# A change to a kernel

A Trainium2 kernel in raw Bass. Each change is traced through the code before it is run; then its result is given, and at the end why.

## The inputs

From the reference program:

~~~python
D_MODEL = 2048
BATCH = 1
SEQ = 512
DEPTH = 1
D_MIX = D_MODEL
WIDTH_A = D_MIX // 2
WIDTH_B = D_MIX - WIDTH_A
CHUNK = 128
HEADS_A = 8
DH_A = WIDTH_A // HEADS_A
HEADS_B = 16
DH_B = WIDTH_B // HEADS_B
Q_BLOCK = 128
EPS = 1e-6
SPLIT_SIZES = (WIDTH_A, WIDTH_A, WIDTH_A, WIDTH_B, WIDTH_B, WIDTH_B, WIDTH_B, HEADS_B)
D_IN = sum(SPLIT_SIZES)
DEPTH_2 = 2
GRID_W = 64
CTX_LEN = 256
GLA_HEADS = 4
GLA_DK = 256
GLA_DV = 256
GLA_KEY_W = GLA_HEADS * GLA_DK
GLA_VAL_W = GLA_HEADS * GLA_DV
GLA_GATE_RANK = 16
GLA_TAU = 16.0
GLA_CHUNK = 64
CONV_W = D_MODEL // 2
CONV_K = 3
POOL_W = D_MODEL
POOL_WINDOWS = (2, 4, 8, 16)
POOL_GROUP = POOL_W // len(POOL_WINDOWS)
E_SIZES = (GLA_KEY_W, GLA_VAL_W, GLA_GATE_RANK, GLA_GATE_RANK, GLA_KEY_W, GLA_VAL_W,
           CONV_W, CONV_W, CONV_W, CONV_W)
E_IN = sum(E_SIZES)
E_STATE_COLS = GLA_KEY_W + GLA_VAL_W + 2 * GLA_GATE_RANK
E_MIX = GLA_VAL_W + CONV_W
O_IN = 2 * POOL_W
LN_EPS = 1e-5
_drawn_inputs = setup_inputs
def setup_inputs(seed=0):
    out = dict(first_inputs(seed))
    for name, value in second_inputs(seed + 1).items():
        if name != "x":
            out[name + "_2"] = value
    return out
def setup_inputs(seed=0):
    import zlib
    import numpy as np
    out = dict(_drawn_inputs(seed))
    spreads = {}
    factors = {'b_ada': 4.917,
     'ln_v_b': 8.0,
     'ctx_2': 8.0,
     'c_ctx_2': 8.0,
     'b_ada_2': 6.424,
     'w_gate_f_2': 8.0,
     'b_gate_f_2': 8.0,
     'w_gate_b_2': 8.0,
     'b_gate_b_2': 8.0,
     'gla_norm_w_2': 47.913,
     'pool_scale_2': 46.305}
    for name, (base, spread) in spreads.items():
        noise = np.random.default_rng([zlib.crc32(name.encode()), seed]).standard_normal(out[name].shape)
        drawn = base * np.exp(spread * noise) if base else spread * noise
        out[name] = jnp.asarray(drawn.astype(out[name].dtype))
    for name, factor in factors.items():
        out[name] = (out[name] * factor).astype(out[name].dtype)
    return out
~~~

## The kernel

This version passes the check below. Parts that the changes do not touch are left out, as marked.

~~~python
import numpy as np
import concourse.bass as bass
from concourse import mybir
P = 128
D = 2048
S = 512
SC = 256
KT = D // P
GC = 512
NT = S // P
NTC = SC // P
EPS, LN_EPS = 1e-6, 1e-5
ALPHA = float(np.float32(4.0 ** 0.25))
TAU = 16.0
HEADS_A, HEADS_B, DH_B = 8, 16, 64
GLA_HEADS, DK = 4, 256
GRID_R, GRID_W = 8, 64
LEVELS = (64, 32, 16, 8, 4, 2, 1)
RING = 4
RAW = 4
NEG = -1.0e30
B1, E_IN = "w_in", "w_in_e_2"
def plan():
    g = []
    def add(name, w, col, n, mode, operand, kt=KT, tile0=0, tok=S, width=GC):
        for i in range(n):
            g.append(dict(name=name, i=i, n=n, w=w, col=col + GC * i, width=width, mode=mode,
                          operand=operand, kt=kt, tile0=tile0 + 4 * i if kt < KT else 0, tok=tok, part=None))
# ... lines 29 to 35 left out
    add("gb", B1, 6144, 2, "T", 0)
    add("wo1", "w_out", 0, 4, "T", 1)
    add("cr", E_IN, 2048, 1, "T", 2, tok=SC, width=P)
    add("ck", E_IN, 0, 2, "N", 2, tok=SC)
# ... lines 40 to 43 left out
    add("ev", E_IN, 1024, 2, "N", 3)
    add("beside", E_IN, 4128, 2 * GLA_HEADS, "T", 3)
    add("egb", E_IN, 3104, 2, "T", 3)
    add("wo2", "w_out_e_2", 0, 4, "T", 4)
    add("xp", "w_in_o_2", 0, 4, "T", 5)
    add("gt", "w_in_o_2", 2048, 4, "T", 5)
    for i in range(4):
        g.append(dict(name="pool", i=i, n=4, w=f"w_pool_2.{i}", col=0, width=GC, mode="T", operand=6,
                      kt=4, tile0=4 * i, tok=S, part=None))
    add("wo3", "w_out_o_2", 0, 4, "T", 7)
# ... lines 54 to 60 left out
    part = 8
    for start, count in ((first["va"], 8), (first["gb"], 5), (first["ck"], 1), (first["r"], 6),
                         (first["egb"] + 1, 8)):
        for j in range(count):
            g[start + j]["part"] = part
            part += 1
    return g, first, total
GROUPS, FIRST, CHUNKS = plan()
DVE_EVAC = ("wo1", "wo2", "wo3", "xp", "pool")
N_START = 8
VEC = {}
# ... lines 72 to 76 left out
NVEC = _at
T_ENTER, T_LOGIT, T_DIAGONAL = 2, 4, 3
T_LEVEL = [2 if n == len(LEVELS) else 1 for n in range(2 * len(LEVELS))]
T_CROSS, T_TAKEN, T_OUT = 5, 1, 2
T_HEAD = T_ENTER + T_LOGIT + T_DIAGONAL
assert T_HEAD + sum(T_LEVEL) + T_CROSS + T_TAKEN + T_OUT == 2 * KT
def first_use(operand):
    return next(n for n, x in enumerate(GROUPS) if x["operand"] == operand)
def early(n):
    if n and GROUPS[n - 1]["operand"] == GROUPS[n]["operand"] or GROUPS[n]["name"] == "cr":
        return 0
    return min(GROUPS[n]["kt"], KT - 4)
def attention_first(k):
    return FIRST[("ua", "ga")[k]]
def level_tiles(n):
    return T_HEAD + sum(T_LEVEL[:n + 1]) if n >= 0 else T_HEAD + n + 1
N_CONST = 7 * P + S
TMP = 0
AT_X_TOK, AT_START, AT_WS_RAW = 0, 8192, 16384
AT_VA, AT_K, AT_V, AT_WST, AT_BS, AT_F, AT_FQ = 2048, 6144, 10240, 14336, 15360, 16384, 16896
AT_NEGF, AT_LOGIT, AT_PT, AT_OTOK, AT_QST, AT_KST = 2048, 3072, 4096, 5120, 14336, 15360
AT_XRES, AT_SQ, AT_RSTD, AT_SUM = 2048, 4096, 8192, 12544
AT_CTOK, AT_KC, AT_VC, AT_RC, AT_WGC = 8704, 8704, 10752, 12800, 13056
AT_LAC, AT_TC, AT_STO = 0, 4096, 13056
AT_RT, AT_WG, AT_VE, AT_ST, AT_VH, AT_G, AT_E, AT_M, AT_AM, AT_R, AT_QB = (
    2048, 2560, 3072, 7168, 8192, 9216, 10240, 11264, 13312, 15360, 15872)
AT_CONV, CONV_SLOTS = 3072, 7
AT_ROWS, AT_GATE = 2048, 4352
AT_OUT = 8704
ARENA = 17408
class Build:
    def __init__(self, nc, A, out):
        self.nc, self.A, self.out = nc, A, out
        f32, f32r, u8 = mybir.dt.float32, mybir.dt.float32r, mybir.dt.uint8
        def sb(name, shape, dt=f32):
            return nc.alloc_sbuf_tensor(name, shape, dt)
# ... lines 113 to 115 left out
        self.w_raw = sb("w_raw", [P, RAW, 2, GC])
        self.w_hi = sb("w_hi", [P, RING, GC], f32r)
        self.w_lo = sb("w_lo", [P, RING, GC], f32r)
        self.a_raw = sb("a_raw", [P, 2, 2, GC])
        self.acc = sb("acc", [P, 2, 2, GC])
        self.const = sb("const", [P, N_CONST])
        self.masks = sb("masks", [P, 2 * len(LEVELS), P], u8)
        self.vec = sb("vec", [P, NVEC])
        self.mod = sb("mod", [P, 144 + 32])
# ... lines 125 to 127 left out
        self.ps = nc.alloc_psum_tensor("ps", [P, 8, GC], f32)
# ... lines 129 to 134 left out
        self.x_sp = nc.dram_tensor("x_spill", (P, KT, S), f32, kind="Internal").ap()
        self.f_sp = nc.dram_tensor("f_spill", (HEADS_B, S), f32, kind="Internal").ap()
        self.s_sp = nc.dram_tensor("state_spill", (P, GLA_HEADS, 4 * DK), f32, kind="Internal").ap()
        self.c_sp = nc.dram_tensor("conv_spill", (P, 2 * GLA_HEADS, 4 * S), f32, kind="Internal").ap()
        self.sems = {}
        self.bank_free = [self.sem("even_banks_free"), self.sem("odd_banks_free")]
        self.w_in = [self.sem(f"weights_in_{i}") for i in range(RAW)]
        self.a_in = [self.sem(f"modulation_in_{i}") for i in range(2)]
        self.start_in = [self.sem(f"start_in_{i}") for i in range(8)]
    def at(self, word, *shape):
        n = 1
        for k in shape:
            n *= k
        assert word + n <= ARENA, (word, shape)
        v = self.arena[:, word:word + n]
        if len(shape) == 2:
            v = v.rearrange("p (a b) -> p a b", a=shape[0])
        if len(shape) == 3:
            v = v.rearrange("p (a b c) -> p a b c", a=shape[0], b=shape[1])
        return v
    def sem(self, name):
        if name not in self.sems:
            self.sems[name] = self.nc.alloc_semaphore(name)
        return self.sems[name]
    def weight(self, g):
        name, _, part = g["w"].partition(".")
        w = self.A[name]
        w = w[0, int(part)] if part else w[0]
        return w.rearrange("(k p) n -> p k n", p=P)
def ordinal(n):
    return sum(x["part"] is not None for x in GROUPS[:n])
def ctx_part(part):
    return 12 <= part < 20
TMP_USERS = ("ua", "ga", "gb", "egb")
def tmp_uses(n):
    return sum(x["name"] in TMP_USERS for x in GROUPS[:n])
def sync_program(B, sp):
    A, sem, at = B.A, B.sem, B.at
    rows = B.Y[:, 15, :].rearrange("p (r c) -> p r c", c=P)
    loads = 0
    def vector(name, src):
        nonlocal loads
        k, n = VEC[name], src.shape[0]
        while n:
            r, q = divmod(k, P)
            m = min(n, P - q)
            sp.dma_start(rows[q:q + m, r, :], src[0:m, :]).then_inc(sem("rows_in"), 16)
            loads += 1
            k, n = k + m, n - m
            src = src[m:, :] if n else src
    cut = lambda a: a.rearrange("(k p) -> k p", p=P)
    vector("c", cut(A["c"][0]))
    vector("c2", cut(A["c_2"][0]))
    vector("cc", cut(A["c_ctx_2"]))
    vector("norm_g", cut(A["norm_g"][0]))
    vector("final_g", cut(A["final_g"]))
    vector("b_ada", cut(A["b_ada"][0]))
    VEC["b_ada_2"] = VEC["b_ada"] + 48
    vector("b_ada_2", A["b_ada_2"].rearrange("l (k p) -> (l k) p", p=P))
    vector("ln_g", A["ln_g_2"].rearrange("l (k p) -> (l k) p", p=P))
    vector("ln_b", A["ln_b_2"].rearrange("l (k p) -> (l k) p", p=P))
    vector("gla_w", cut(A["gla_norm_w_2"][0]))
    vector("conv", A["conv_w_2"][0].rearrange("t (k p) -> (t k) p", p=P))
    vector("pool_s", cut(A["pool_scale_2"][0]))
    assert loads == N_ROW_LOADS, loads
    sp.dma_start(B.const[:, :], A["const"]).then_inc(sem("const_in"), 16)
    ring = at(AT_START, 8, 1024)
    w_ada = A["w_ada"][0].rearrange("(k p) n -> p k n", p=P)
    for n in range(64):
        pair, kt = divmod(n, KT)
        if n >= 8:
            sp.wait_ge(sem("acc_step"), start_step(n - 8))
        sp.dma_start(ring[:, n % 8, :], w_ada[:, kt, pair * 1024:(pair + 1) * 1024]).then_inc(B.start_in[n % 8], 16)
        if n == 7:
            sp.dma_start(at(AT_X_TOK, NT, D), A["x"][0].rearrange("(n p) d -> p n d", p=P)).then_inc(sem("x_in"), 16)
            sp.dma_start(at(AT_WS_RAW, HEADS_A, P), A["w_s"][0].rearrange("h t s -> t h s")).then_inc(sem("ws_in"), 16)
            sp.dma_start(B.bf[96:112, :], A["b_f"].rearrange("o h -> h o")).then_inc(sem("bf_in"), 16)
            sp.dma_start(B.a_raw[:, :, :, :].rearrange("p a b c -> p (a b c)")[:, 0:2 * len(LEVELS) * P],
                         A["masks"]).then_inc(sem("masks_in"), 16)
    sp.wait_ge(sem("x_turned"), KT)
    sp.dma_start(B.x_sp, B.Y[:, :, :]).then_inc(sem("spilled"), 16)
    def spill_stream(m):
        sp.wait_ge(sem("scaled"), 4 * (m + 1))
        sp.dma_start(B.x_sp, B.Y[:, :, :]).then_inc(sem("spilled"), 16)
    def weights(n, m, r=0):
        g = GROUPS[n]
        slot = (g["kc"] // 2 + m) % RAW
        if g["kc"] + 2 * m >= 2 * RAW:
            sp.wait_ge(sem("lo_done"), r * 8 + (g["kc"] + 2 * m - 2 * RAW + 2))
        tiles = slice(2 * m, 2 * m + 2) if isinstance(r, int) else bass.ds(r * 8 + 2 * m, 2)
        sp.dma_start(B.w_raw[:, slot, :, 0:g["width"]],
                     B.weight(g)[:, tiles, g["col"]:g["col"] + g["width"]]).then_inc(B.w_in[slot], 16)
    def modulation(n, m):
        part, o = GROUPS[n]["part"], ordinal(n)
        if part is None:
            return
        src = A["w_ada"][0] if part < 12 else A["w_ada_2"][(part - 12) // 12]
        src = src.rearrange("(k p) n -> p k n", p=P)
        c = part % 12 * GC
        if o or m >= 2:
            sp.wait_ge(sem("part_tile"), KT * o + 2 * m - 2)
        sp.dma_start(B.a_raw[:, m % 2, :, :], src[:, 2 * m:2 * m + 2, c:c + GC]).then_inc(B.a_in[m % 2], 16)
    def stream(n, middle=None):
        pairs = GROUPS[n]["kt"] // 2
        before = n and GROUPS[n - 1]["part"] is not None
        if GROUPS[n]["part"] is None and not before and not middle and pairs == 8 and GROUPS[n]["name"] != "egb":
            with sp.Fori(0, 2) as r:
                for m in range(4):
                    weights(n, m, r)
            return
        for m in range(pairs):
            weights(n, m)
            if GROUPS[n]["name"] == "egb":
                conv_loads(GROUPS[n]["i"], m)
            if m < LAG and before and not (middle and m == 2):
                modulation(n - 1, 8 - LAG + m)
            if middle and m == 1:
                if before:
                    modulation(n - 1, 7)
                middle()
            if m >= LAG:
                modulation(n, m - LAG)
    def residual(n):
        i = GROUPS[n]["i"]
        if i == 0:
            if GROUPS[n]["name"] == "wo2":
                sp.wait_ge(sem("conv_done"), 8)
            sp.wait_ge(sem("spilled"), 16 * (1 + ("wo1", "wo2", "wo3").index(GROUPS[n]["name"])))
            sp.wait_ge(B.bank_free[(n - 1) % 2], (n - 1) // 2 + 1)
        else:
            sp.wait_ge(B.bank_free[(n - 1) % 2], (n - 1) // 2 + 1)
        sp.dma_start(at(AT_XRES, 4, S), B.x_sp[:, 4 * i:4 * i + 4, :]).then_inc(sem("residual_in"), 16)
    def attention_turn(r, k):
        g = GROUPS[attention_first(k)]
        def f_row(q, h):
            sp.wait_ge(sem("logits"), r * 16 + (32 * k + 8 * q + 4 * h + 4))
            sp.dma_start(at(AT_NEGF, 2, S)[:, h, :],
                         B.f_sp[bass.ds(r * 4 + (8 * k + 2 * q + h), 1), :].to_broadcast([P, S]))\
                .then_inc(B.sem(f"f_row_in_{h}"), 16)
        for m in range(KT // 2):
            slot = (g["kc"] // 2 + m) % RAW
            sp.wait_ge(sem("lo_done"), r * 16 + (g["kc"] + 2 * m - 2 * RAW + 2))
            sp.dma_start(B.w_raw[:, slot, :, :],
                         B.weight(g)[:, 2 * m:2 * m + 2, bass.ds(r * GC + g["col"], GC)]).then_inc(B.w_in[slot], 16)
            if m in (2, 4):
                f_row(0, m // 2 - 1)
            if m in (6, 7):
                f_row(1, m - 6)
    def state_stores():
        spill_stream(1)
        sp.wait_ge(sem("states_out"), 1)
        sp.dma_start(B.s_sp.rearrange("p h w -> p (h w)"), at(AT_STO, 1, 4096)[:, 0, :]).then_inc(sem("states_spilled"), 16)
    def head_loads(i):
        at_int = isinstance(i, int)
        gate_weights(B, sp, at(AT_WG, 2, DK), slice(0, DK) if at_int else bass.ds(i * DK, DK), sem("head_in"))
        sp.dma_start(at(AT_ST, 1, 4 * DK)[:, 0, :], B.s_sp[:, i, :] if at_int else
                     B.s_sp[:, bass.ds(i, 1), :].rearrange("p o w -> p (o w)")).then_inc(sem("head_in"), 16)
    def beside_store(k, i):
        sp.wait_ge(sem("beside_left"), i * 8 + (4 * k + 8))
        rows = B.c_sp[:, 2 * i + k, :] if isinstance(i, int) else \
            B.c_sp[:, bass.ds(i * 2 + k, 1), :].rearrange("p o w -> p (o w)")
        sp.dma_start(rows, B.a_raw[:, :, :, :].rearrange("p a b c -> p (a b c)")).then_inc(sem("beside_stored"), 16)
    def head_turn(i):
        g = GROUPS[FIRST["beside"]]
        for m in range(KT):
            slot = (g["kc"] // 2 + m) % RAW
            sp.wait_ge(sem("lo_done"), i * 32 + (g["kc"] + 2 * m - 2 * RAW + 2))
# ... lines 302 to 305 left out
            if m == 1 and isinstance(i, int):
                state_in()
            if m == 3 and not isinstance(i, int):
                sp.wait_ge(sem("o_mm"), i)
                head_loads(i)
            if m == 5 and not isinstance(i, int):
                beside_store(1, i - 1)
            if m == 12:
                beside_store(0, i)
    def state_in():
        sp.wait_ge(sem("states_spilled"), 16)
        sp.wait_ge(sem("gates_cleared"), 2)
        head_loads(0)
    def conv_loads(i, m):
        if i == 0 and m == 3:
            sp.wait_ge(sem("heads_done"), GLA_HEADS + 1)
            beside_store(1, GLA_HEADS - 1)
            sp.wait_ge(sem("beside_stored"), 16 * (2 * GLA_HEADS + 1))
        j = m - 3 if i == 0 else m + 5
        if 0 <= j < 8:
            if j >= CONV_SLOTS:
                sp.wait_ge(sem("conv_done"), j - CONV_SLOTS + 1)
            src = B.c_sp.rearrange("p (v h) (t s) -> p v (h t) s", v=4, t=4)
            sp.dma_start(at(AT_CONV, CONV_SLOTS, 4, S)[:, j % CONV_SLOTS, :, :], src[:, :, j, :])\
                .then_inc(B.sem(f"conv_in_{j}"), 16)
    middles = {FIRST["r"]: state_stores}
    sp.wait_ge(sem("masks_made"), 1)
    sp.wait_ge(sem("acc_step"), start_step(63))
    sp.dma_start(at(AT_BS, 1, HEADS_A * P)[:, 0, :],
                 A["b_s"].rearrange("o h t -> o (h t)").to_broadcast([P, HEADS_A * P])).then_inc(sem("bs_in"), 16)
    names = [x["name"] for x in GROUPS]
    for n, name in enumerate(names):
        g = GROUPS[n]
        if name == "beside":
            if g["i"] == 0:
                head_turn(0)
                with sp.Fori(1, GLA_HEADS) as i:
                    head_turn(i)
            continue
        if name in ("ua", "ga"):
            if g["i"] == 0:
                with sp.Fori(0, 2) as r:
                    attention_turn(r, name == "ga")
            continue
        stream(n, middles.get(n))
        if name == "xp" and g["i"] == 0:
            spill_stream(2)
        if name == "va" and g["i"] == 1:
            sp.wait_ge(sem("op_tile"), KT)
            for r, v in enumerate(("ln_v_g", "ln_v_b")):
                sp.dma_start(at(TMP, 2, 1024)[:, r, :], A[v].to_broadcast([P, 1024])).then_inc(sem("ln_rows_in"), 16)
        if name == "q" and g["i"] == 0:
            sp.wait_ge(sem("f_summed"), 1)
            sp.dma_start(B.f_sp, B.arena[96:112, AT_F:AT_F + S]).then_inc(sem("f_spilled"), 16)
            sp.wait_ge(sem("f_spilled"), 16)
            for b in range(NT):
                sp.dma_start(at(AT_FQ, NT, HEADS_B)[:, b, :],
                             B.f_sp[:, b * P:(b + 1) * P].rearrange("h p -> p h")).then_inc(sem("f_cols_in"), 16)
        if name in ("wo1", "wo2", "wo3"):
            residual(n)
        if name == "wo1" and g["i"] == 3:
            sp.dma_start(at(AT_CTOK, NTC, D), A["ctx_2"][0].rearrange("(n p) d -> p n d", p=P)).then_inc(sem("ctx_in"), 16)
        if name == "cr":
            sp.wait_ge(sem("gates_cleared"), 1)
            gate_weights(B, sp, at(AT_WGC, 2, 1024), slice(0, 1024), sem("ctx_gates_in"))
    for t in range(NT):
        sp.wait_ge(sem("out_rows"), t + 1)
        sp.dma_start(B.out[0, t * P:(t + 1) * P, :], at(AT_OUT, 2, D)[:, t % 2, :]).then_inc(sem(f"out_done_{t % 2}"), 16)
    for k in range(2):
        sp.wait_ge(sem(f"out_done_{k}"), 16 * NT // 2)
def gate_weights(B, sp, dst, cols, signal):
    for d, (w, b) in enumerate((("w_gate_f_2", "b_gate_f_2"), ("w_gate_b_2", "b_gate_b_2"))):
        sp.dma_start(dst[16 * d:16 * d + 16, d, :], B.A[w][0][:, cols]).then_inc(signal, 16)
        sp.dma_start(dst[32:33, d, :], B.A[b][0:1, cols]).then_inc(signal, 16)
N_ROW_LOADS = 12
LAG = 3
def start_step(n):
    pair, kt = divmod(n, KT)
    return 34 * pair + 2 + 2 * (kt + 1)
def pool_program(B, pool):
    nc, sem, at = B.nc, B.sem, B.at
    n = FIRST["wo1"]
    pool.wait_ge(B.bank_free[n % 2], n // 2 + 1)
    nc.gpsimd.memset(at(AT_WGC, 1, 2048)[0:33, 0, :], 0.0)
    nc.gpsimd.drain()
    nc.gpsimd.memset(B.arena[32:33, AT_RC:AT_RC + SC], 1.0)
    nc.gpsimd.drain()
    nc.gpsimd.memset(B.small[0:1, 95:96], 0.0).then_inc(sem("gates_cleared"), 1)
    pool.wait_ge(sem("states_out"), 1)
    nc.gpsimd.memset(at(AT_WG, 1, 512)[0:33, 0, :], 0.0)
    nc.gpsimd.drain()
    nc.gpsimd.memset(B.arena[32:33, AT_RT:AT_RT + S], 1.0)
    nc.gpsimd.drain()
    nc.gpsimd.memset(B.small[0:1, 95:96], 0.0).then_inc(sem("gates_cleared"), 1)
def scalar_program(B, act):
    nc, sem, at, ps, Y = B.nc, B.sem, B.at, B.ps, B.Y
    ACT = mybir.ActivationFunctionType
    f32 = mybir.dt.float32
    Act = nc.scalar.activation
    def high_tile(c, width):
        raw, fill = c // 2 % RAW, c // (2 * RAW)
        if c % 2 == 0:
            act.wait_ge(B.w_in[raw], 16 * (fill + 1))
        if c >= RING:
            act.wait_ge(sem("w_used"), c - RING + 1)
        Act(B.w_hi[:, c % RING, 0:width], B.w_raw[:, raw, c % 2, 0:width], ACT.Copy).then_inc(sem("hi_done"), 1)
    def step(n, t):
        c, k, width = GROUPS[n]["kc"], GROUPS[n]["kt"], GROUPS[n]["width"]
        after = GROUPS[n + 1]["width"] if n + 1 < len(GROUPS) else 0
        if t < k - 4:
            high_tile(c + 4 + t, width)
        elif after:
            high_tile(c + 4 + t, after)
    def ahead(n):
        c, k, width = GROUPS[n]["kc"], GROUPS[n]["kt"], GROUPS[n]["width"]
        after = GROUPS[n + 1]["width"] if n + 1 < len(GROUPS) else 0
        if k == KT and after == width and not early(n):
            with act.Fori(0, 2) as r:
                for t in range(c + 4, c + 12):
                    raw = t // 2 % RAW
                    if t % 2 == 0:
                        act.wait_ge(B.w_in[raw], r * 16 + 16 * (t // (2 * RAW) + 1))
                    act.wait_ge(sem("w_used"), r * 8 + (t - RING + 1))
                    Act(B.w_hi[:, t % RING, 0:width], B.w_raw[:, raw, t % 2, 0:width],
                        ACT.Copy).then_inc(sem("hi_done"), 1)
        else:
            for t in range(early(n), k):
                step(n, t)
    def conv_ahead(n):
        for t in range(KT):
            high_tile(GROUPS[n]["kc"] + 4 + t, GC)
            for j in range(8):
                if CONV_AT[j] == (GROUPS[n]["i"], t):
                    act.wait_ge(sem(f"conv_in_{j}"), 16)
                    x = at(AT_CONV, CONV_SLOTS, 4, S)[:, j % CONV_SLOTS, 3, :]
                    Act(x, x, ACT.Silu).then_inc(sem("conv_gate"), 1)
    def split_hi(operand, src, tok=S, tiles=KT, ready=None):
        if operand:
            last = max(x["kc"] + x["kt"] for x in GROUPS if x["operand"] == operand - 1)
            act.wait_ge(sem("w_used"), last)
        for t in range(tiles):
            Act(B.op_hi[:, t, 0:tok], src(t), ACT.Copy).then_inc(sem("op_high"), 1)
            if 4 <= t < 4 + early(first_use(operand)):
                step(first_use(operand), t - 4)
    def from_mod(operand, tok=S, m=None):
        def src(t):
            if m is not None and t % 4 == 0 and t < 12:
                gains(m, t // 4 + 1)
            act.wait_ge(sem("modulated"), modulated(operand) + t + 1)
            return at(TMP, 4, S)[:, t % 4, 0:tok]
        split_hi(operand, src, tok)
    def from_y(operand, first=0, tiles=KT):
        def src(t):
            return Y[:, t, :]
        split_hi(operand, src)
    def norm(m, chunks=4):
        sqr = at(AT_SQ, 2, 2048)
        for j in range(4):
            if m >= 2:
                act.wait_ge(sem("centred"), 4 * (m - 2) + j + 1)
            elif m == 1:
                n = FIRST["wo1"] + j
                act.wait_ge(B.bank_free[n % 2], n // 2 + 1)
            if m == 0:
# ... lines 470 to 485 left out
    def gains(m, j):
        gain = VEC["norm_g"] if m == 0 else VEC["final_g"] if m == 1 else VEC["ln_g"] + 16 * (m - 2)
        act.wait_ge(sem("normed"), 4 * m + j + 1)
        for t in range(4 * j, 4 * j + 4):
            scale = B.vec[:, gain + t:gain + t + 1]
            if m < 2:
                last = Act(Y[:, t, :], Y[:, t, :], ACT.Copy, scale=scale)
            else:
                b = VEC["ln_b"] + 16 * (m - 2) + t
                last = Act(Y[:, t, :], Y[:, t, :], ACT.Identity, scale=scale, bias=B.vec[:, b:b + 1])
        last.then_inc(sem("scaled"), 1)
# ... lines 497 to 505 left out
    for n, g in enumerate(GROUPS):
        name, i = g["name"], g["i"]
        if name == "beside":
            if i == 0:
                gla_scalar(B, act)
            continue
        if name in ("ua", "ga"):
            if i == 0:
                attention_scalar(B, act, name == "ga")
            continue
        if name == "egb":
            conv_ahead(n)
        else:
            ahead(n)
        bank = 4 * (n % 2)
        free = B.bank_free[n % 2]
        if name not in DVE_EVAC:
            act.wait_ge(sem("w_used"), g["kc"] + g["kt"])
        banks = ps[:, bank:bank + 4, :]
# ... lines 525 to 553 left out
        if name == "gb" and i == 1:
            act.wait_ge(sem("mixer_out"), 1)
            from_y(1)
        if name == "wo1" and i == 3:
            from_mod(2, SC)
        if name == "cr":
# ... lines 560 to 577 left out
        if name == "gt":
            Act(at(AT_GATE, KT, S)[:, 4 * i:4 * i + 4, :], banks, ACT.Silu).then_inc(free, 1)
            if i == 3:
                act.wait_ge(sem("pooled"), 4)
                from_y(6)
        if name == "egb" and i == 1:
            act.wait_ge(sem("mixer_out"), 2)
            from_y(4)
        if name == "wo2" and i == 3:
            norm(2, 1)
            from_mod(5, m=2)
        if name == "pool" and i == 3:
            act.wait_ge(sem("mixer_out"), 3)
            from_y(7)
# ... lines 592 to 600 left out
CONV_AT = [(0, 9), (0, 12), (0, 15), (1, 1), (1, 4), (1, 7), (1, 10), (1, 13)]
MOD_OPERANDS = {0: 0, 2: 16, 3: 32, 5: 48}
def modulated(operand):
    return MOD_OPERANDS[operand]
def attention_scalar(B, act, k):
    nc, sem, at, ps, Y = B.nc, B.sem, B.at, B.ps, B.Y
    ACT = mybir.ActivationFunctionType
    Act = nc.scalar.activation
    logit, p_t = at(AT_LOGIT, 2, S), at(AT_PT, 2, S)
    kc = GROUPS[attention_first(k)]["kc"]
    if not k:
        act.sem_inc(sem("p_taken"), 1)
        act.sem_inc(sem("gate_left"), 4)
    with act.Fori(0, 2) as i:
        made = 4
        def high_to(tiles):
            nonlocal made
            while made < tiles:
                c = kc + made
                if c % 2 == 0:
                    act.wait_ge(B.w_in[c // 2 % RAW], i * 32 + 16 * (c // (2 * RAW) + 1))
                act.wait_ge(sem("w_used"), i * 16 + (c - RING + 1))
                Act(B.w_hi[:, c % RING, :], B.w_raw[:, c // 2 % RAW, c % 2, :], ACT.Copy).then_inc(sem("hi_done"), 1)
                made += 1
# ... lines 625 to 651 left out
def pair_out(B, act, i, k, q):
    act.wait_ge(B.sem("o_turned"), i * 2 + (4 * k + q + 3))
    act.sem_inc(B.sem("scalar_passed"), 1)
    B.nc.scalar.activation(B.Y[:, bass.ds(i * 2 + (4 * k + q + 8), 1), :], B.ps[:, 6:7, :],
                           mybir.ActivationFunctionType.Copy).then_inc(B.sem("o_taken"), 1)
def context_scalar(B, act):
    nc, sem, at, ps = B.nc, B.sem, B.at, B.ps
    ACT = mybir.ActivationFunctionType
# ... lines 660 to 672 left out
def gla_scalar(B, act):
    nc, sem, at, ps, Y = B.nc, B.sem, B.at, B.ps, B.Y
    ACT = mybir.ActivationFunctionType
# ... lines 676 to 678 left out
    tot = B.small[:, 0:16]
    first = FIRST["beside"]
    kc = GROUPS[first]["kc"]
    nc.scalar.drain()
    act.sem_inc(sem("beside_left"), 4)
    act.sem_inc(sem("beside_stored"), 16)
    act.wait_ge(sem("part_tile"), KT * ordinal(first))
    with act.Fori(0, GLA_HEADS) as i:
        made = 4
        def high_to(tiles):
            nonlocal made
            while made < tiles:
                c = kc + made
                if c % 2 == 0:
                    act.wait_ge(B.w_in[c // 2 % RAW], i * 64 + 16 * (c // (2 * RAW) + 1))
                act.wait_ge(sem("w_used"), i * 32 + (c - RING + 1))
                Act(B.w_hi[:, c % RING, :], B.w_raw[:, c // 2 % RAW, c % 2, :], ACT.Copy).then_inc(sem("hi_done"), 1)
                made += 1
        def leave(k):
            act.wait_ge(sem("w_used"), i * 32 + (kc + KT * (k + 1)))
            act.wait_ge(sem("beside_stored"), i * 32 + 16 * (k + 1))
            out = B.a_raw[:, :, :, :].rearrange("p a b c -> p (a b) c")
            for b in range(4):
                Act(out[:, b, :], ps[:, b, :], ACT.Copy).then_inc(sem("beside_left"), 1)
# ... lines 703 to 717 left out
        Act(B.small[:, 16:32], tot, ACT.Exp, scale=1.0 / TAU).then_inc(sem("block_decays"), 1)
        for n in range(2 * len(LEVELS)):
            h, d = LEVELS[n // 2], n % 2
            act.wait_ge(sem("distances"), i * 14 + n + 1)
# ... lines 722 to 750 left out
        Act(at(AT_R, 1, S), at(AT_R, 1, S), ACT.Exp, scale=-0.5).then_inc(sem("o_deviation"), 1)
        high_to(36)
    nc.scalar.drain().then_inc(B.bank_free[(FIRST["egb"] - 1) % 2], GLA_HEADS)
    nc.scalar.drain().then_inc(B.bank_free[FIRST["egb"] % 2], GLA_HEADS)
def tensor_program(B, pe):
    nc, sem, at, ps, Y = B.nc, B.sem, B.at, B.ps, B.Y
    f32 = mybir.dt.float32
    mm = nc.tensor.matmul
    def turn(out, src, rows=P):
        return nc.tensor.transpose(out, src, B.ident[0:rows, 0:rows])
    def reduce_parts(parity, out):
        for v in range(2):
            for j in range(4):
                last = mm(out[:, 4 * v + j:4 * v + j + 1], B.acc[:, parity, v, j * P:(j + 1) * P], B.ones[:, 0:1],
                          start=True, stop=True)
        return last
    def tile_products(g, n, slot, t, taken=None, left=None):
        bank = 4 * (n % 2)
# ... lines 769 to 771 left out
        if g["mode"] == "T":
            w, tok = g["width"], g["tok"]
            for j in range((w + P - 1) // P):
                m = min(P, w - j * P)
                if left:
                    left(j)
                if j == 3 and taken is not None:
                    pe.wait_ge(sem("part_taken"), taken)
                dst = ps[0:m, bank + j, 0:tok]
# ... lines 781 to 784 left out
        else:
            for j in range(g["tok"] // P):
                if j == 3 and taken is not None:
                    pe.wait_ge(sem("part_taken"), taken)
                dst = ps[:, bank + j, :]
# ... lines 790 to 792 left out
                last = mm(dst, B.op_hi[:, k, rows], lo, start=False, stop=last_t)
        return last
    def group(n, r=None):
        g = GROUPS[n]
        c = lambda v, per: v if r is None else r * per + v
        if n >= 2:
            pe.wait_ge(B.bank_free[n % 2], c(n // 2, 1))
        pending = n >= 2 and GROUPS[n - 2]["part"] is not None
        taken = c(ordinal(n - 1), 2) if pending else None
        hook = n >= 1 and GROUPS[n - 1]["part"] is not None
        for t in range(g["kt"]):
            pe.wait_ge(sem("lo_done"), c(g["kc"] + t + 1, 32))
            pe.wait_ge(sem("op_tile"), KT * g["operand"] + g["tile0"] + t + 1)
            tile_products(g, n, (g["kc"] + t) % RING, t, taken if t == 0 else None).then_inc(sem("w_used"), 1)
            if hook and t == 5:
                o = ordinal(n)
                pe.wait_ge(sem("part_tile"), c(KT * o, 2 * KT))
                pe.wait_ge(B.bank_free[(n - 1) % 2], c((n - 1) // 2 + 1, 1))
                reduce_parts((o - 1) % 2, ps[:, 4 * ((n + 1) % 2) + 3, :]).then_inc(sem("part_summed"), 1)
    def norm_sums(m):
        if m >= 2:
            name = ("wo2", "wo3")[m - 2]
            for n in (FIRST[name] + 2, FIRST[name] + 3):
                pe.wait_ge(B.bank_free[n % 2], n // 2 + 1)
            pe.wait_ge(sem("tiles_added"), m - 1)
            for t in range(2):
                last = mm(ps[:, 3, :], B.ones, at(AT_SUM, 2, S)[:, t, :], start=t == 0, stop=t == 1)
            last.then_inc(sem("summed"), 1)
    def norm_squares(m):
        sqr = at(AT_SQ, 2, 4, S)
        for j in range(4):
            pe.wait_ge(sem("squared"), 4 * m + j + 1)
            for t in range(4):
                last = mm(ps[:, 7, :], B.ones, sqr[:, j % 2, t, :], start=j + t == 0, stop=j + t == 6)
            last.then_inc(sem("squares_summed"), 1)
# ... lines 828 to 847 left out
    for p in range(4):
        pe.wait_ge(sem("acc_step"), 34 * (p + 1))
        reduce_parts(p % 2, ps[:, 0, 8 * p:8 * p + 8]).then_inc(sem("start_summed"), 1)
    def run(first, pairs):
        beside = lambda n: [GROUPS[k]["part"] is not None for k in (n - 2, n - 1, n)]
        assert all(beside(first + 2 * k) == beside(first) for k in range(pairs))
        if pairs == 1:
            group(first)
            group(first + 1)
        else:
            with pe.Fori(0, pairs) as r:
                group(first, r)
                group(first + 1, r)
    F = FIRST
# ... lines 862 to 868 left out
    run(F["gb"], 1)
    run(F["wo1"], 1)
    run(F["wo1"] + 2, 1)
    pe.wait_ge(sem("ctx_in"), 16)
    c_tok = at(AT_CTOK, NTC, D)
# ... lines 874 to 891 left out
    gla_tensor(B, pe, tile_products)
    run(F["egb"], 1)
    run(F["wo2"], 1)
    run(F["wo2"] + 2, 1)
# ... lines 896 to 901 left out
    for i in range(4):
        group(F["pool"] + i)
    run(F["wo3"], 2)
    norm_sums(3)
# ... lines 906 to 915 left out
def mixer_tensor(B, pe):
    nc, sem, at, ps, Y = B.nc, B.sem, B.at, B.ps, B.Y
    mm = nc.tensor.matmul
    for n in (FIRST["v"], FIRST["v"] + 1):
        pe.wait_ge(B.bank_free[n % 2], n // 2 + 1)
    pe.wait_ge(sem("part_taken"), ordinal(FIRST["v"] + 1))
    pe.wait_ge(sem("value_normed"), 2)
    pe.wait_ge(sem("ws_masked"), 1)
# ... lines 924 to 934 left out
    nc, sem, at, ps = B.nc, B.sem, B.at, B.ps
# ... lines 936 to 940 left out
        def tile(t):
            pe.wait_ge(sem("lo_done"), i * 16 + (g["kc"] + t + 1))
            def left(bank):
                pe.wait_ge(sem("gate_left"), i * 4 + (8 * k + bank + 1))
            tile_products(g, 0, (g["kc"] + t) % RING, t, left=left if t == 0 else None).then_inc(sem("w_used"), 1)
        def turn_outputs(q):
            pe.wait_ge(sem("o_scaled"), i * 16 + (32 * k + 8 * q + 10))
            for b in range(NT):
                last = nc.tensor.transpose(ps[:, 6, b * P:(b + 1) * P], o_tok[:, q, b, :], B.ident)
            last.then_inc(sem("o_turned"), 1)
# ... lines 951 to 983 left out
def context_tensor(B, pe):
    nc, sem, at, ps = B.nc, B.sem, B.at, B.ps
    mm = nc.tensor.matmul
    for n in (FIRST["cv"], FIRST["cv"] + 1):
        pe.wait_ge(B.bank_free[n % 2], n // 2 + 1)
    pe.wait_ge(sem("part_taken"), ordinal(FIRST["ck"] + 1))
    pe.wait_ge(sem("ctx_gates_in"), 64)
    pe.wait_ge(sem("normed"), 8)
# ... lines 992 to 1000 left out
    for d in range(2):
        for t in range(NTC):
            for c in range(2):
                bank = 4 * d + 2 * t + c
                tri = (B.tri_gt, B.tri_lt)[d]
                other = t == d
                mm(ps[:, bank, :], tri, la[:, bank, :], start=True, stop=not other)
                last = mm(ps[:, bank, :], B.ones, la[:, 4 * d + 2 * (1 - t) + c, :], start=False, stop=True) if other else last
    nc.tensor.drain().then_inc(sem("ctx_sums"), 1)
    pe.wait_ge(sem("ctx_keys"), 1)
    keys, vc = at(AT_TC, 2, 2, 1024), at(AT_VC, NTC, 1024)
    for h in range(GLA_HEADS):
        for d in range(2):
            for a in range(2):
# ... lines 1015 to 1019 left out
def gla_tensor(B, pe, tile_products):
    nc, sem, at, ps = B.nc, B.sem, B.at, B.ps
# ... lines 1022 to 1025 left out
    primed = at(AT_G, 4, 2, P)
    for n in (FIRST["ev"], FIRST["ev"] + 1):
        pe.wait_ge(B.bank_free[n % 2], n // 2 + 1)
    pe.wait_ge(sem("part_taken"), ordinal(FIRST["ev"] + 1))
    kc = GROUPS[FIRST["beside"]]["kc"]
    with pe.Fori(0, GLA_HEADS) as i:
        used = 0
        def tiles(count):
            nonlocal used
            for _ in range(count):
                k, t = divmod(used, KT)
                g = GROUPS[FIRST["beside"] + k]
                pe.wait_ge(sem("lo_done"), i * 32 + (kc + used + 1))
                def left(bank):
                    pe.wait_ge(sem("beside_left"), i * 8 + (4 * k + bank + 1))
                tile_products(g, 0, (kc + used) % RING, t, left=left if t == 0 else None).then_inc(sem("w_used"), 1)
                used += 1
# ... lines 1043 to 1057 left out
        tiles(T_DIAGONAL)
        for n in range(2 * len(LEVELS)):
            d = n % 2
            pe.wait_ge(sem("weighted"), i * 14 + n + 1)
# ... lines 1062 to 1064 left out
            def queries(block):
                return block.rearrange("p (s t) -> p s t", t=2 * h)[:, :, (1 - d) * h:(2 - d) * h]
            for b in range(NT):
                for a in range(2):
# ... lines 1069 to 1075 left out
        for j in range(NT):
            for b in range(NT):
                if j == b:
                    continue
                for a in range(2):
                    blk = lambda x, y: x[:, a, y * P:(y + 1) * P]
# ... lines 1082 to 1107 left out
        last.then_inc(sem("o_summed"), 1)
    pe.wait_ge(sem("heads_done"), GLA_HEADS + 1)
def vector_program(B, dve):
    nc, sem, at, ps, Y = B.nc, B.sem, B.at, B.ps, B.Y
    ALU, AX = mybir.AluOpType, mybir.AxisListType
    f32 = mybir.dt.float32
    V = nc.vector
    def low_tile(c, width):
        dve.wait_ge(sem("hi_done"), c + 1)
        if c >= RING:
            dve.wait_ge(sem("w_used"), c - RING + 1)
        V.tensor_tensor(B.w_lo[:, c % RING, 0:width], B.w_raw[:, c // 2 % RAW, c % 2, 0:width],
                        B.w_hi[:, c % RING, 0:width].bitcast(f32), ALU.subtract).then_inc(sem("lo_done"), 1)
    def part_tile(n, t, r=0):
        part, o = GROUPS[n]["part"], ordinal(n)
        vectors = [(VEC["c"] if part < 12 else VEC["c2"])] + ([VEC["cc"]] if ctx_part(part) else [])
        dve.wait_ge(B.a_in[t // 2 % 2], r * 32 + 16 * (4 * o + t // 4 + 1))
        if o or t or not isinstance(r, int):
            dve.wait_ge(sem("part_tile"), r * 8 + KT * o + t)
        for v, first in enumerate(vectors):
            col = B.vec[:, first + t:first + t + 1] if isinstance(r, int) else B.vec[:, bass.ds(r * 8 + (first + t), 1)]
            sums = B.acc[:, o % 2, v, :]
            last = V.scalar_tensor_tensor(out=sums, in0=B.a_raw[:, t // 2 % 2, t % 2, :], scalar=col, in1=sums,
                                          op0=ALU.mult, op1=ALU.add)
        last.then_inc(sem("part_tile"), 1)
    def clear_sums(n):
        if GROUPS[n]["part"] is not None:
            V.memset(B.acc[:, ordinal(n) % 2, :, :], 0.0)
            V.drain()
    def step(n, t):
        g = GROUPS[n]
        after = GROUPS[n + 1]["width"] if n + 1 < len(GROUPS) else 0
        if t < g["kt"] - 4:
            low_tile(g["kc"] + 4 + t, g["width"])
        elif after:
            low_tile(g["kc"] + 4 + t, after)
        if g["part"] is not None:
            part_tile(n, t)
        if g["name"] == "egb":
            for j in range(8):
                if CONV_AT[j] == (g["i"], t):
                    conv_tile(j)
    def ahead(n):
        g = GROUPS[n]
        c, k, width, part = g["kc"], g["kt"], g["width"], g["part"]
        after = GROUPS[n + 1]["width"] if n + 1 < len(GROUPS) else 0
        if not early(n):
            clear_sums(n)
        if k == KT and after == width and not early(n) and g["name"] != "egb":
            with dve.Fori(0, 2) as r:
                for t in range(8):
# ... lines 1159 to 1161 left out
                    V.tensor_tensor(B.w_lo[:, x % RING, 0:width], B.w_raw[:, x // 2 % RAW, x % 2, 0:width],
                                    B.w_hi[:, x % RING, 0:width].bitcast(f32), ALU.subtract).then_inc(sem("lo_done"), 1)
                    if part is not None:
                        part_tile(n, t, r)
        else:
            for t in range(early(n), k):
                step(n, t)
        if n and GROUPS[n - 1]["part"] is not None:
            take_part(GROUPS[n - 1]["part"], ps[:, 4 * ((n + 1) % 2) + 3, :], ordinal(n))
    def conv_tile(j):
        dve.wait_ge(sem(f"conv_in_{j}"), 16)
# ... lines 1173 to 1188 left out
    def take_part(part, bank, count):
        dve.wait_ge(sem("part_summed"), count)
        put_part(part, bank[:, 0:4], 4 * part)
        if ctx_part(part):
            put_part(part, bank[:, 4:8], 144 + 4 * (part - 12))
        V.drain().then_inc(sem("part_taken"), 1)
    def put_part(part, sums, col):
        bias = B.vec[:, VEC["b_ada"] + 4 * part:VEC["b_ada"] + 4 * part + 4]
        V.tensor_tensor(B.mod[:, col:col + 4], sums, bias, ALU.add)
        if part % 12 // 4 == 1:
            V.drain()
            V.tensor_scalar(B.mod[:, col:col + 4], B.mod[:, col:col + 4], 1.0, None, ALU.add)
    def split_lo(t, src, tok=S, signal=True):
        V.tensor_tensor(B.op_lo[:, t, 0:tok], src, B.op_hi[:, t, 0:tok].bitcast(f32), ALU.subtract)\
            .then_inc(sem("op_tile"), 1)
    def last_use(operand):
        return max(x["kc"] + x["kt"] for x in GROUPS if x["operand"] == operand)
    def modulate(operand, shift, scale, src, tok=S, ready=None):
        if operand:
            dve.wait_ge(sem("w_used"), last_use(operand - 1))
# ... lines 1209 to 1213 left out
        for t in range(KT + 2):
            if t < KT:
                if t >= 4:
                    dve.wait_ge(sem("op_tile"), KT * operand + t - 3)
                if ready:
                    ready(t)
                V.tensor_scalar(buf[:, t % 4, 0:tok], src(t), B.mod[:, scale + t:scale + t + 1],
                                B.mod[:, shift + t:shift + t + 1], ALU.mult, ALU.add).then_inc(sem("modulated"), 1)
            if t >= 2:
# ... lines 1223 to 1228 left out
    def split_y(operand):
        V.drain().then_inc(sem("mixer_out" if operand != 6 else "pooled_all"), 1)
        dve.wait_ge(sem("w_used"), last_use(operand - 1))
        n = first_use(operand)
        clear_sums(n)
        for t in range(KT):
            dve.wait_ge(sem("op_high"), KT * operand + t + 1)
            split_lo(t, Y[:, t, :])
            if 4 <= t < 4 + early(n):
                step(n, t - 4)
# ... lines 1239 to 1254 left out
    def norm_chunk(j):
        y = Y[:, 4 * j:4 * j + 4, :]
        V.tensor_tensor(y, y, at(AT_RSTD, 1, S).to_broadcast([P, 4, S]), ALU.mult).then_inc(sem("normed"), 1)
    V.memset(B.small[:, :], 0.0)
    ring = at(AT_START, 8, 1024)
# ... lines 1260 to 1277 left out
    V.tensor_copy(B.masks[:, :, :].rearrange("p l c -> p (l c)"),
                  B.a_raw[:, :, :, :].rearrange("p a b c -> p (a b c)")[:, 0:2 * len(LEVELS) * P])\
        .then_inc(sem("masks_made"), 1)
    dve.wait_ge(sem("start_summed"), 4)
    V.tensor_tensor(B.mod[:, 0:32], ps[:, 0, 0:32], B.vec[:, VEC["b_ada"]:VEC["b_ada"] + 32], ALU.add)
# ... lines 1283 to 1288 left out
    def scaled(m):
        def ready(t):
            if t % 4 == 0:
                if m != 1 and t < 12:
                    norm_chunk(t // 4 + 1)
                dve.wait_ge(sem("scaled"), 4 * m + t // 4 + 1)
        return ready
    y_tile = lambda t: Y[:, t, :]
    for c in range(4):
        low_tile(c, GC)
    modulate(0, 0, 16, y_tile, ready=scaled(0))
    for n, g in enumerate(GROUPS):
        name, i = g["name"], g["i"]
        if name == "beside":
            if i == 0:
                gla_vector(B, dve)
            continue
        if name in ("ua", "ga"):
            if i == 0:
                attention_vector(B, dve, name == "ga")
            continue
        ahead(n)
        bank = 4 * (n % 2)
# ... lines 1312 to 1317 left out
        if name == "f":
            for k in range(FIRST["va"], FIRST["va"] + 2):
                dve.wait_ge(B.bank_free[k % 2], k // 2 + 1)
            stats = B.small[:, 16:16 + 48].rearrange("p (a s) -> p a s", s=12)
# ... lines 1322 to 1367 left out
        if name in TMP_USERS:
# ... lines 1369 to 1374 left out
            if name == "gb" and i == 1:
                split_y(1)
            if name == "egb" and i == 1:
                split_y(4)
        if name in ("wo1", "wo2", "wo3"):
            k = ("wo1", "wo2", "wo3").index(name)
            dve.wait_ge(sem("residual_in"), 16 * (4 * k + i + 1))
            gate = 48 * k + 32
# ... lines 1383 to 1392 left out
            if k:
# ... lines 1394 to 1401 left out
                if i == 3:
                    V.drain().then_inc(sem("tiles_added"), 1)
            if name == "wo1" and i == 3:
                def turned(t):
                    dve.wait_ge(sem("ctx_turned"), t + 1)
# ... lines 1407 to 1421 left out
        if name == "gt" and i == 3:
            split_y(6)
        if name == "pool":
            if i == 0:
                m = FIRST["gt"] + 3
                for k in (m - 1, m):
                    dve.wait_ge(B.bank_free[k % 2], k // 2 + 1)
# ... lines 1429 to 1436 left out
def attention_vector(B, dve, k):
    nc, sem, at, ps, Y = B.nc, B.sem, B.at, B.ps, B.Y
    ALU, AX = mybir.AluOpType, mybir.AxisListType
    V = nc.vector
    logit, neg_f, f_col, o_tok = at(AT_LOGIT, 2, S), at(AT_NEGF, 2, S), at(AT_FQ, NT, HEADS_B), at(AT_OTOK, 2, NT, P)
    kc = GROUPS[attention_first(k)]["kc"]
    if not k:
        dve.wait_ge(sem("f_cols_in"), 64)
        dve.sem_inc(sem("score_slots"), 2)
        dve.sem_inc(sem("o_scaled"), 2)
    with dve.Fori(0, 2) as i:
        made = 4
        def low_to(tiles):
            nonlocal made
            while made < tiles:
                c = kc + made
                dve.wait_ge(sem("hi_done"), i * 16 + (c + 1))
                dve.wait_ge(sem("w_used"), i * 16 + (c - RING + 1))
                V.tensor_tensor(B.w_lo[:, c % RING, :], B.w_raw[:, c // 2 % RAW, c % 2, :],
                                B.w_hi[:, c % RING, :].bitcast(mybir.dt.float32), ALU.subtract)\
                    .then_inc(sem("lo_done"), 1)
                made += 1
        for u in range(18):
            if u < 16:
# ... lines 1461 to 1466 left out
                L = logit[:, u % 2, 0:w]
# ... lines 1468 to 1494 left out
def context_vector(B, dve):
    nc, sem, at, ps = B.nc, B.sem, B.at, B.ps
    ALU = mybir.AluOpType
    V = nc.vector
# ... lines 1499 to 1504 left out
    dve.wait_ge(sem("ctx_decays"), 1)
    for n in (FIRST["ck"], FIRST["ck"] + 1):
        dve.wait_ge(B.bank_free[n % 2], n // 2 + 1)
    kv = at(AT_TC, 2, 2 * 1024)
# ... lines 1509 to 1511 left out
def gla_vector(B, dve):
    nc, sem, at, ps, Y = B.nc, B.sem, B.at, B.ps, B.Y
    ALU = mybir.AluOpType
    V = nc.vector
# ... lines 1516 to 1524 left out
    with dve.Fori(0, GLA_HEADS) as i:
        made = 4
        def low_to(tiles):
            nonlocal made
            while made < tiles:
                c = kc + made
                dve.wait_ge(sem("hi_done"), i * 32 + (c + 1))
                dve.wait_ge(sem("w_used"), i * 32 + (c - RING + 1))
                V.tensor_tensor(B.w_lo[:, c % RING, :], B.w_raw[:, c // 2 % RAW, c % 2, :],
                                B.w_hi[:, c % RING, :].bitcast(mybir.dt.float32), ALU.subtract)\
                    .then_inc(sem("lo_done"), 1)
                made += 1
# ... lines 1537 to 1555 left out
        def distance(n):
            h, d = LEVELS[n // 2], n % 2
            x = (G, E)[d].rearrange("p a (s t) -> p (a s) t", t=2 * h)
            m = M[:, d, :, :].rearrange("p a (s t) -> p (a s) t", t=2 * h)
            if n >= 2:
                dve.wait_ge(sem("level_scores"), i * 14 + n - 1)
            V.tensor_tensor(m, x, x[:, :, h:h + 1].to_broadcast([P, 2 * S // (2 * h), 2 * h]), ALU.subtract)\
                .then_inc(sem("distances"), 1)
        def take(n):
            h, d = LEVELS[n // 2], n % 2
            dve.wait_ge(sem("level_scores"), i * 14 + n + 1)
            if n:
                dve.wait_ge(sem("level_taken"), i * 14 + n)
            dve.sem_inc(sem("vector_passed"), 1)
            V.copy_predicated(am_diag, B.masks[:, n:n + 1, :].to_broadcast([P, NT, P]),
                              ps[:, 5 + n % 3, :].rearrange("p (b t) -> p b t", t=P)).then_inc(sem("level_taken"), 1)
# ... lines 1572 to 1619 left out
        R = at(AT_R, S)
# ... lines 1621 to 1628 left out
def pool_vector(B, dve, i, banks, free):
    nc, sem, at, Y = B.nc, B.sem, B.at, B.Y
    ALU = mybir.AluOpType
    V = nc.vector
# ... lines 1633 to 1655 left out
def model_kernel(nc, A, out):
    B = Build(nc, A, out)
    with nc.Block() as block:
        @block.sync
        def _(sp):
            with nc.allow_non_contiguous_dma(reason="columns of small tables"):
                sync_program(B, sp)
        @block.gpsimd
        def _(pool):
            pool_program(B, pool)
        @block.scalar
        def _(act):
            scalar_program(B, act)
        @block.vector
        def _(dve):
            vector_program(B, dve)
        @block.tensor
        def _(pe):
            tensor_program(B, pe)
# ... lines 1675 to 1687 left out
_INS = ["x", "c", "norm_g", "w_ada", "b_ada", "w_in", "ln_v_g", "ln_v_b", "w_s", "b_s", "b_f", "w_out", "final_g",
# ... lines 1689 to 1691 left out
def kernel(**inputs):
# ... lines 1693 to 1697 left out
    A, feeds = {}, {}
    for name, a in arrays.items():
        feeds[f"in_{name}"] = a
        A[name] = nc.dram_tensor(f"in_{name}", a.shape, mybir.dt.from_np(a.dtype), kind="ExternalInput").ap()
    out = nc.dram_tensor("out_0", (1, S, D), mybir.dt.float32, kind="ExternalOutput").ap()
# ... lines 1703 to 1705 left out
~~~

## The check

Each version is built for the chip and then run in the instruction-level simulator with its race detector on. The run must end, and the outputs must be finite and agree with the reference within bounds. A version can fail by a data race, a semaphore race, a deadlock, NaN or inf, wrong values, a read of memory that it has not written, or a refusal by the build. The simulator fills memory that was never written with NaN and refuses most reads of bytes that still belong to an earlier tile.

## Change 1, to the kernel above

~~~diff
--- before.py
+++ after.py
@@ -224,20 +224,9 @@
         tiles = slice(2 * m, 2 * m + 2) if isinstance(r, int) else bass.ds(r * 8 + 2 * m, 2)
         sp.dma_start(B.w_raw[:, slot, :, 0:g["width"]],
                      B.weight(g)[:, tiles, g["col"]:g["col"] + g["width"]]).then_inc(B.w_in[slot], 16)
-    def modulation(n, m):
-        part, o = GROUPS[n]["part"], ordinal(n)
-        if part is None:
-            return
-        src = A["w_ada"][0] if part < 12 else A["w_ada_2"][(part - 12) // 12]
-        src = src.rearrange("(k p) n -> p k n", p=P)
-        c = part % 12 * GC
-        if o or m >= 2:
-            sp.wait_ge(sem("part_tile"), KT * o + 2 * m - 2)
-        sp.dma_start(B.a_raw[:, m % 2, :, :], src[:, 2 * m:2 * m + 2, c:c + GC]).then_inc(B.a_in[m % 2], 16)
     def stream(n, middle=None):
         pairs = GROUPS[n]["kt"] // 2
-        before = n and GROUPS[n - 1]["part"] is not None
-        if GROUPS[n]["part"] is None and not before and not middle and pairs == 8 and GROUPS[n]["name"] != "egb":
+        if not middle and pairs == 8 and GROUPS[n]["name"] != "egb":
             with sp.Fori(0, 2) as r:
                 for m in range(4):
                     weights(n, m, r)
@@ -246,14 +235,8 @@
             weights(n, m)
             if GROUPS[n]["name"] == "egb":
                 conv_loads(GROUPS[n]["i"], m)
-            if m < LAG and before and not (middle and m == 2):
-                modulation(n - 1, 8 - LAG + m)
             if middle and m == 1:
-                if before:
-                    modulation(n - 1, 7)
                 middle()
-            if m >= LAG:
-                modulation(n, m - LAG)
     def residual(n):
         i = GROUPS[n]["i"]
         if i == 0:
@@ -382,21 +365,39 @@
 def start_step(n):
     pair, kt = divmod(n, KT)
     return 34 * pair + 2 + 2 * (kt + 1)
+def part_loads(B, pool, groups):
+    for n in groups:
+        part, o = GROUPS[n]["part"], ordinal(n)
+        if part is None:
+            continue
+        src = B.A["w_ada"][0] if part < 12 else B.A["w_ada_2"][(part - 12) // 12]
+        src = src.rearrange("(k p) n -> p k n", p=P)
+        c = part % 12 * GC
+        for m in range(KT // 2):
+            if o or m >= 2:
+                pool.wait_ge(B.sem("part_tile"), KT * o + 2 * m - 2)
+            B.nc.gpsimd.dma_start(B.a_raw[:, m % 2, :, :], src[:, 2 * m:2 * m + 2, c:c + GC]).then_inc(B.a_in[m % 2], 16)
 def pool_program(B, pool):
     nc, sem, at = B.nc, B.sem, B.at
     n = FIRST["wo1"]
+    pool.wait_ge(sem("masks_made"), 1)
+    part_loads(B, pool, range(FIRST["wo1"] + 1))
     pool.wait_ge(B.bank_free[n % 2], n // 2 + 1)
     nc.gpsimd.memset(at(AT_WGC, 1, 2048)[0:33, 0, :], 0.0)
     nc.gpsimd.drain()
     nc.gpsimd.memset(B.arena[32:33, AT_RC:AT_RC + SC], 1.0)
     nc.gpsimd.drain()
     nc.gpsimd.memset(B.small[0:1, 95:96], 0.0).then_inc(sem("gates_cleared"), 1)
+    part_loads(B, pool, range(FIRST["wo1"] + 1, FIRST["r"]))
     pool.wait_ge(sem("states_out"), 1)
     nc.gpsimd.memset(at(AT_WG, 1, 512)[0:33, 0, :], 0.0)
     nc.gpsimd.drain()
     nc.gpsimd.memset(B.arena[32:33, AT_RT:AT_RT + S], 1.0)
     nc.gpsimd.drain()
     nc.gpsimd.memset(B.small[0:1, 95:96], 0.0).then_inc(sem("gates_cleared"), 1)
+    part_loads(B, pool, range(FIRST["r"], FIRST["beside"]))
+    pool.wait_ge(sem("beside_stored"), 16 * (2 * GLA_HEADS + 1))
+    part_loads(B, pool, range(FIRST["beside"], len(GROUPS)))
 def scalar_program(B, act):
     nc, sem, at, ps, Y = B.nc, B.sem, B.at, B.ps, B.Y
     ACT = mybir.ActivationFunctionType
~~~

### Trace

1. The hunks in order.
 - `modulation` is removed from `sync_program`. It wrote `a_raw[:, m % 2]`, incremented `a_in[m % 2]` and waited on `part_tile`.
 - `stream` loses `before`. Its rolled branch is now chosen by `not middle and pairs == 8 and GROUPS[n]["name"] != "egb"`.
 - The unrolled branch loses its modulation calls.
 - `part_loads` is new: the same DMAs issued from GpSimd, with the same slot, semaphore and wait values.
 - `pool_program` gains a wait on `masks_made`, three calls of `part_loads` between its memsets, a wait on `beside_stored`, and a fourth call.

2. Slot reuse in `a_raw`. Can a load overwrite a pair still in use?
 - The wait is `part_tile >= KT * o + 2 * m - 2`. For o=0, m=0 and 1 have no wait, and m=2 waits for 2, so tiles 0 and 1 (slot 0) are finished.
 - For o=1, m=0 waits for 14, so tiles 12 and 13 of part 0, the last in slot 0, are finished. For m=1 it waits for 16, which covers tiles 14 and 15 in slot 1. For o=27, m=7 it waits for 444, so tiles 10 and 11 of that part are done.
 - The reader waits `a_in[t // 2 % 2] >= r * 32 + 16 * (4 * o + t // 4 + 1)` before each tile. The increments of one `a_in` therefore never overlap in flight: the next load follows a `part_tile` that consumed the former count. These waits close the question.

3. The first load against the masks. SP loads the masks into `a_raw`, and VectorE copies them out with `.then_inc(sem("masks_made"), 1)`. Pool now waits for that before any part load, so the o=0 loads without a `part_tile` wait are ordered behind the copy.

4. Can Pool's program order form a cycle?
 - The first call includes wo1 group 0 and ends on `part_tile` values produced while that group runs. Only afterwards does Pool wait for its `bank_free`. No printed wait in that group needs `gates_cleared`.
 - Loads for wo1 groups 1 and 2 and for ck follow the first memsets. SP needs `gates_cleared` only after cr.
 - Before r, Pool waits `states_out`. The old SP order also put modulation(r, 0) at m=3, behind the middle at m=1, where `state_stores` waits for `states_out`. The r loads are thus held by the same event as before. The context lines that raise it are left out, but the dependency is unchanged.
 - No cycle appears.

5. `a_raw` around the beside section.
 - ScalarE waits `part_tile >= KT * ordinal(first)` before using `a_raw` as its staging buffer, so all earlier part loads have landed and been consumed.
 - Afterwards Pool waits `16 * (2 * GLA_HEADS + 1)` = 144. ScalarE adds 16 once and eight stores add 128, total 144, so every store must complete first. The last store is issued in `conv_loads` at egb group 0, m=3, and needs no later part. This closes.

6. Operand legality. The new DMAs are fp32 to fp32, DRAM to SBUF. The Trainium skill (DMA: Bandwidth & Descriptors) says that GpSimd DMAs are generated by its Q7 cores and may be held up while VectorE uses a two-port mode. That is delay, not error, and the full +16 still marks all data landed.

7. Which groups move to the rolled SP loop? Every 16-tile group with a part or behind one now does, apart from middles and egb. The loop is
 `with sp.Fori(0, 2) as r: for m in range(4): weights(n, m, r)`.
 Its body is traced once, with r a register. Inside `weights` the guard is Python:
 `if g["kc"] + 2 * m >= 2 * RAW:` with the wait `r * 8 + (g["kc"] + 2 * m - 2 * RAW + 2)`.
 For a group with kc=16, m=0 gives 16 >= 8; trip r=0 waits 10 and r=1 waits 18. Group tile 8 is global tile 24, overwriting the slot of tiles 16 and 17, and `lo_done >= 18` covers those. Good for kc >= 8.

8. What about kc=0? The guard tests 0, 2, 4, 6 against 8 and is false for all m, so the traced body contains no wait at all. It is executed on r=1 too, where the real tiles are 8 to 15. Did the removed condition keep that group out of this branch?
 - The lines listing the first groups are left out, so its identity has to follow from printed ones. The printed `start in ((first["va"], 8), ...)` begins the parts at va. The f code waits for `bank_free` of both va groups, q waits for `f_summed`, and `attention_turn` waits for `logits`, so f, q, ua and ga come after va. `mixer_tensor` waits `part_taken` for `ordinal(FIRST["v"] + 1)`, which fits eight parts over va, va, f, q, q, k, k, v.
 - va group 0 is therefore the first group: kc=0, ordinal 0, kt=16, with a part. The old test `GROUPS[n]["part"] is None` sent it to the unrolled loop. The new test admits it.

9. Run it by hand before the change: m=0..3 fill slots 0..3 without waiting. At m=4, 0+8 >= 8, so SP waits `lo_done >= 2`, then refills slot 0. At m=5 it waits for 4, at m=6 for 6, at m=7 for 8.
 After the change:
 - r=0: tiles 0-1 to slot 0, 2-3 to slot 1, 4-5 to slot 2, 6-7 to slot 3.
 - r=1: `bass.ds(r * 8 + 2 * m, 2)` gives tiles 8-9, 10-11, 12-13, 14-15 to slots 0, 1, 2, 3, with no semaphore wait.
 Eight DMAs are issued back to back.

10. Does anything else order them? ScalarE reads slot 0 in `high_tile` after `w_in[0] >= 16`; VectorE reads the same bytes in `low_tile` after `hi_done`. The SP wait on `start_step(63)` precedes all eight DMAs and concerns `acc_step` only. No SP wait stands between the two trips. The skill's DMA page says that two DMAs on one engine or queue are not ordered in completion, so even the two writes of slot 0 are unordered. ScalarE's and VectorE's reads of tiles 0 and 1 are likewise unordered against the write of tiles 8 and 9.

11. Side effect: `w_in[0]` receives 16 from each of two in-flight DMAs, so `w_in[0] >= 16` can be met by mixed increments, the sharing hazard that page warns of. This stems from the same missing wait. Overwritten weights would also give wrong values, but the memory conflict comes first.

12. Weighing. The Pool move holds up: slot reuse, masks, the beside buffer and progress are all closed. The widened rolled branch loses the `lo_done` waits for tiles 8 to 15 of the first group, on every schedule and at the start of the weight stream. The forecast is a data race on `w_raw`; a semaphore race on `w_in` is the nearest alternative, then wrong values.

Verdict before the run: it fails with a data race (chance of passing: 4 in 100).

### Result

The version failed with a data race.

~~~text
RaceCondition: Single-core race (core 0)
WRITE(w_raw) without proper synchronization with prior op WRITE(w_raw) that updates weights_in_0 to 16, but this WRITE only waited on weights_in_0 >= 0. Both are SDMA packets (numbered per (queue, engine) ring, over the whole run, in the order their producers registered them): prior is packets on HWDGE queue of SP (qSPDynamicHW) engines 0,1,2,3,4,5,6,7,8,9,10,11,12,13,14,15 (#83 on engine 0); current is packets on HWDGE queue of SP (qSPDynamicHW) engines 0,1,2,3,4,5,6,7,8,9,10,11,12,13,14,15 (#87 on engine 0): same ring (engine 0), but no packet from #83 up to (not including) #87 carries DMB o [cut]
Prior Instruction I-207 :  SP DMACopy out=[dt.float32@w_raw_set:[[4096, 128], [512, 2], [1, 512]], R64[SP_bcreg0_lo:SP_bcreg0_hi]] in=[dt.float32@in_w_in_set:R[SP_tmp_205][[7184, 128], [919552, 2], [1, 512]], R64[SP_bcreg0_lo:SP_bcreg0_hi]] queue=qSPDynamicHW mode=Copy oob_is_err=True cce_op=AluOpType.bypass single_packet=False ant_dge_precooked=True  update:S[weights_in_0]+=16
Current Instruction I-207 :  SP DMACopy out=[dt.float32@w_raw_set:[[4096, 128], [512, 2], [1, 512]], R64[SP_bcreg0_lo:SP_bcreg0_hi]] in=[dt.float32@in_w_in_set:R[SP_tmp_205][[7184, 128], [919552, 2], [1, 512]], R64[SP_bcreg0_lo:SP_bcreg0_hi]] queue=qSPDynamicHW mode=Copy oob_is_err=True cce_op=AluOpType.bypass single_packet=False ant_dge_precooked=True  update:S[weights_in_0]+=16
~~~

## Trying a fix

Step 9 found this: the message's prior and current I-207 are one rolled DMA, writing `w_raw` for `weights_in_0` as packets #83 and #87 with only a wait for 0. The repair keeps `kc` 0 unrolled; among the printed sites, only `stream` selects this loop.

~~~diff
--- before.py
+++ after.py
@@ -227,5 +227,5 @@
     def stream(n, middle=None):
         pairs = GROUPS[n]["kt"] // 2
-        if not middle and pairs == 8 and GROUPS[n]["name"] != "egb":
+        if not middle and pairs == 8 and GROUPS[n]["name"] != "egb" and GROUPS[n]["kc"] >= 2 * RAW:
             with sp.Fori(0, 2) as r:
                 for m in range(4):
~~~

The first group returns to the unrolled loop, whose loads from m=4 wait for `lo_done` 2, 4, 6 and 8. Every other rolled group has `kc` at least 16, so its guard holds on both trips. The risk is a fault hidden so far in the Pool loads: a cycle around `states_out`, or an ordering that the old SP waits on `part_tile` supplied. The printed waits close both, so passing is likely. Chance of passing: 85 in 100.

The patched version passed the check.

The run confirms that keeping `kc` 0 unrolled removes the fault; the patched version was not run on a chip. The patch cures it, and gives up only the rolled form of the first group. A wait in `weights` for the second trip would be another place to mend. "The printed waits close both" says too much: the lines that raise `states_out` are left out, so the absence of a cycle there rests on the run.

## Why change 1 failed

The deciding rule is in the message and in the Trainium skill's page on DMA (DMA: Bandwidth & Descriptors): a later write on the same ring is not ordered after an earlier one by the ring itself. The kernel orders them by a semaphore wait that implies the earlier write has landed, and here there was none. Before the change, `GROUPS[n]["part"] is None` kept the first group out of the loop.

On a chip. The refill could do harm there too, since nothing holds it behind the first write or behind its ScalarE and VectorE reads (not run).

The trace in hindsight. The forecast was right, and steps 8 to 10 decided it. Step 1 is false in "three calls of `part_loads` between its memsets": one stands before them all, one between the two blocks, one after. Step 8 inferred that va group 0 comes first, with `kc` 0, because lines of `plan` are left out; its order "va, va, f, q, q, k, k, v" is partly a guess. The wait for `logits` that it cites does not place the groups, because the lines that raise `logits` are left out; the wait for `f_cols_in` in `attention_vector`, raised after the first q group, is better evidence that ua follows q. The reported wait of >= 0 supports a first group without a guard. The patched version settles, for the simulator, the Pool doubts of steps 2 to 6. Step 11's mixed `w_in` increments are absent from the patched version, where `lo_done` separates the fills.

To carry over. When a change lets more groups into a register loop whose wait sits under a Python `if` on the first trip's indices, evaluate that `if` for the earliest group and check that the later trips still get the wait they need.
